# A change to a kernel

A Trainium2 kernel in raw Bass. Each change is traced through the code before it is run; then its result is given, and at the end why.

## The inputs

From the reference program:

~~~python
D_MODEL = 1024
BATCH = 1
SEQ = 512
DEPTH = 1
D_MIX = D_MODEL
ATTN_HEAD_DIM = 64
ATTN_HEADS = (D_MIX // 2) // ATTN_HEAD_DIM
ATTN_KV_HEADS = 2
ATTN_WIDTH = ATTN_HEADS * ATTN_HEAD_DIM
ATTN_KV_WIDTH = ATTN_KV_HEADS * ATTN_HEAD_DIM
WINDOW = 128
BLOCK = 128
ROPE_THETA = 10000.0
GLA_HEADS = 4
GLA_WIDTH = D_MIX - ATTN_WIDTH
GLA_DV = GLA_WIDTH // GLA_HEADS
GLA_DK = GLA_DV // 2
GLA_QK_WIDTH = GLA_HEADS * GLA_DK
GLA_GATE_RANK = 16
GLA_GATE_TAU = 16.0
GLA_CHUNK = 64
D_FF = 2816
PLE_DIM = 256
EPS = 1e-6
IN_SIZES = (ATTN_WIDTH, ATTN_KV_WIDTH, ATTN_KV_WIDTH,
            GLA_QK_WIDTH, GLA_QK_WIDTH, GLA_WIDTH, GLA_GATE_RANK, GLA_WIDTH)
D_IN = sum(IN_SIZES)
DEPTH_2 = 2
CHUNK = 64
Q_BLOCK = 128
ROPE_THETA_2 = 500000.0
ROPE_FRACTION = 4
NORM_EPS = 1e-6
N_MIXERS = 2
DIFF_HEAD_DIM = 64
DIFF_HEADS = D_MODEL // (2 * DIFF_HEAD_DIM)
DIFF_V_DIM = 2 * DIFF_HEAD_DIM
DSA_HEAD_DIM = 64
DSA_HEADS = D_MODEL // DSA_HEAD_DIM
DSA_Q_RANK = D_MODEL // 4
def setup_inputs(seed=0):
    out = dict(first_inputs(seed))
    for name, value in second_inputs(seed + 1).items():
        if name != "x":
            out[name + "_2"] = value
    return out
def setup_inputs(seed=0):
    import zlib
    import numpy as np
    out = dict(_drawn_inputs(seed))
    spreads = {}
    factors = {'q_norm': 7.131,
     'k_norm': 6.378,
     'attn_sinks': 7.237,
     'gla_b_gate': 2.745,
     'ple_gate_norm': 4.716,
     'norm_mix_2': 2.681,
     'norm_mlp_2': 2.733,
     'diff_q_norm_2': 5.074,
     'diff_k_norm_2': 5.011,
     'diff_lam_k1_2': 6.801,
     'diff_subln_2': 4.07,
     'dsa_cq_norm_2': 7.723,
     'dsa_q_norm_2': 8.0,
     'dsa_k_norm_2': 8.0}
    for name, (base, spread) in spreads.items():
        noise = np.random.default_rng([zlib.crc32(name.encode()), seed]).standard_normal(out[name].shape)
        drawn = base * np.exp(spread * noise) if base else spread * noise
        out[name] = __import__('jax').numpy.asarray(drawn.astype(out[name].dtype))
    for name, factor in factors.items():
        out[name] = (out[name] * factor).astype(out[name].dtype)
    return out
~~~

## The kernel

This version passes the check below. Parts that the changes do not touch are left out, as marked.

~~~python
from contextlib import ExitStack
import math
import numpy as np
import concourse.bass as bass
from concourse import mybir
F32 = mybir.dt.float32
F32R = mybir.dt.float32r
BF16 = mybir.dt.bfloat16
I32 = mybir.dt.int32
U8 = mybir.dt.uint8
ALU = mybir.AluOpType
ACT = mybir.ActivationFunctionType
AX = mybir.AxisListType
P = 128
D = 1024
S = 512
KT = D // P
NT = S // P
BC = 256
EPS = 1e-6
BIG = 1e30
# ... lines 22 to 38 left out
def constants():
# ... lines 40 to 42 left out
    sel = np.zeros((P, 3, 46), np.float32)
# ... lines 44 to 65 left out
    first = np.where(kj < P, -BIG, band).astype(np.float32)
# ... lines 67 to 78 left out
    at, n = {}, 0
# ... lines 80 to 97 left out
def program(nc, io, out):
    at = plan()
    NB = at["end"]
    ctx = ExitStack()
    with ctx:
# ... lines 103 to 105 left out
        def sem(name):
            if name not in sems:
                sems[name] = ctx.enter_context(nc.semaphore(name))
            return sems[name]
# ... lines 110 to 116 left out
        KB = KT * S * 4
# ... lines 118 to 125 left out
        xg2_hi, xg2_lo, h2_hi, h2_lo, free_x2, free_h2 = h_hi, h_lo, xg_hi, xg_lo, free_h, free_x
# ... lines 127 to 129 left out
        rstd_tok = sb("rstd_tok", [P, NT])
        buf_a = sb("buf_a", [P, 2, S])
        buf_b = sb("buf_b", [P, 2, S])
        buf_c = sb("buf_c", [P, 2, S])
# ... lines 134 to 136 left out
        sq = alias("sq", [P, 2, S], F32, 4 * KB + 2 * S * 4)
        rs_hi = alias("rs_hi", [P, S], F32R, 4 * KB + S * 4)
        rs_part = nc.alloc_sbuf_tensor_at("rs_part", [P, 2, P], F32R, offset=buf_d_at)
        rs_sq = sb("rs_sq", [P, P])
# ... lines 141 to 148 left out
        gcol = sb("gcol", [P, 8])
        ident = sb("ident", [P, P])
        ident_bf = sb("ident_bf", [P, P], BF16)
        sel = sb("sel", [P, 3, 46])
# ... lines 153 to 157 left out
        eps = sb("eps", [P, 1])
        one = sb("one", [P, 1])
        sm = sb("sm", [P, 96])
        sums3 = sb("sums3", [P, 2, 8])
        recip3 = sb("recip3", [P, 2, 8])
        rs_q = sb("rs_q", [P, NT, 2 * KT])
# ... lines 164 to 176 stand in the diff
        PACK = {"dq": 0, "dk": 2, "qi": 4, "kx": 5, "sq": 6, "sk": 8}
        def packed(r):
            return sem(f"rope_in{r % 2}"), 32 * (r // 2 + 1) - (16 if r % 2 and r >= PACK["kx"] else 0)
        def turned_back(r):
# ... lines 181 to 194 left out
        def hi(e, c, j=0):
            if c >= NB:
                return
            e.wait_ge(sem(f"landed{c % 2}"), 16 * j + 16 * (c // 2 + 1))
            if c >= 2:
                e.wait_ge(sem("pe_blk"), 2 * j + (c - 1))
            n = used(c)
            e.activation(w_hi[:, c % 2, 0:n], w_raw[:, c % 2, 0:n], ACT.Copy).then_inc(sem("hi_done"), 1)
        def lo(e, c, j=0):
            if c >= NB:
                return
            e.wait_ge(sem("hi_done"), 2 * j + (c + 1))
            n = used(c)
            e.tensor_tensor(w_lo[:, c % 2, 0:n], w_raw[:, c % 2, 0:n], w_hi[:, c % 2, 0:n].bitcast(F32),
                            ALU.subtract).then_inc(sem("lo_done"), 1)
        def two(c, m):
            return bank[2 * (c % 2) + m]
# ... lines 212 to 221 left out
        gq = arena[:, 3584:4608].rearrange("p (k t) -> p k t", t=S)
# ... lines 223 to 230 left out
        v2 = arena[:, 4096:8192].rearrange("p (n f) -> p n f", n=NT)
        q2 = free_h2[:, 0:KT, :]
# ... lines 233 to 235 left out
        cq = free_h2[:, 0:2, :]
        kw = free_h2[:, 2, :]
        index_score = [None, free_h2[:, 13, :], free_h2[:, 12, :], free_h2[:, 14:16, 256:512]]
        p0 = [b[:, :, :] for b in (buf_c, buf_d)]
# ... lines 240 to 272 left out
        GN = {
            "gq": dict(tiles=[(aq[:, t, :], t, t, gcol[:, 0:1]) for t in range(4)] + [(ak, 4, 4, gains[:, G_KN:G_KN + 1])],
                       pairs=[aq[:, 0:2, :], aq[:, 2:4, :], ak.unsqueeze(1)], sel=0),
            "dq": dict(tiles=[(q2[:, t, :], q2[:, t, :], t, gcol[:, 1:2]) for t in range(KT)], sel=0,
                       pairs=[q2[:, 2 * i:2 * i + 2, :] for i in range(4)]),
            "dk": dict(tiles=[(k2[:, t, :], k2[:, t, :], t, gains[:, G_DK:G_DK + 1]) for t in range(KT)], sel=0,
                       pairs=[k2[:, 2 * i:2 * i + 2, :] for i in range(4)]),
            "kx": dict(tiles=[(kw, ki, 0, None)], pairs=[kw.unsqueeze(1)], sel=0),
            "sk": dict(tiles=[(k2[:, t, :], k2[:, t, :], t, gains[:, G_SK:G_SK + 1]) for t in range(KT)], sel=0,
                       pairs=[k2[:, 2 * i:2 * i + 2, :] for i in range(4)]),
            "sq": dict(tiles=[(None, None, t, None) for t in range(KT)], sel=0,
# ... lines 284 to 297 stand in the diff
            return bank[6 + i % 2]
        def xg(p):
            return (xg_hi, xg_lo) if p < 4 else (xg2_hi, xg2_lo)
        def hidden(p):
            return (h_hi, h_lo) if p < 4 else (h2_hi, h2_lo)
# ... lines 303 to 307 left out
        def _(sp):
# ... lines 309 to 319 left out
            def row(r, src):
# ... lines 321 to 378 left out
                    sp.wait_ge(sem("pe_blk"), at["mix"])
# ... lines 380 to 391 left out
            sp.wait_ge(sem("pe_blk"), at["wout1"] + 1)
# ... lines 393 to 447 left out
            sp.wait_ge(sem("evac"), c + 4)
# ... lines 449 to 490 left out
        def _(pe):
            def mm(out, lhsT, rhs, start=True, stop=True):
                return pe.matmul(out, lhsT, rhs, start=start, stop=stop)
            def mm3(out, w, a, first, last):
                mm(out, w[0], a[0], first, False)
                mm(out, w[0], a[1], False, False)
                return mm(out, w[1], a[0], False, last)
            def begin(c, j=0):
                wait_lo(pe, c, j)
                if c >= 2 or not isinstance(j, int):
                    pe.wait_ge(sem("evac"), 2 * j + (c - 1))
            def wtile(c, k, m, width=P):
                at0 = k * BC + m * P
                return w_hi[:, c % 2, at0:at0 + width], w_lo[:, c % 2, at0:at0 + width]
            def blk(c, j=0, a=(xg_hi, xg_lo), nk=KT, ms=(0, 1), waits={}, after=None):
                begin(c, j)
                for k in range(nk):
                    for s_, v in waits.get(k, ()):
                        pe.wait_ge(s_, v)
                    for m in ms:
                        last = mm3(two(c, m), wtile(c, k, m), (a[0][:, k, :], a[1][:, k, :]), k == 0, k == nk - 1)
                    if k == nk - 1:
                        last.then_inc(sem("pe_blk"), 1)
                    if after:
                        after(k)
            def tok_part(c, m, width, per_bank, after=None, a=(xg_hi, xg_lo), mid=None):
                for t in range(NT):
                    dst = two(c, m + t // per_bank)[:, (t % per_bank) * width:(t % per_bank + 1) * width]
                    ts = slice(t * P, (t + 1) * P)
# ... lines 520 to 524 left out
                        last.then_inc(sem("pe_blk"), 1)
                    if after:
                        after(t)
            def tok_blk(c, after=None, a=(xg_hi, xg_lo), mid=None):
                begin(c)
                tok_part(c, 0, BC, 2, after, a, mid)
# ... lines 531 to 540 left out
            def ffn(name, groups, p, gated, between=None, before_down=None, last_down=None):
                for g, tiles in enumerate(groups):
# ... lines 543 to 556 left out
                    waits = {0: [(sem("h_done"), h0 + tiles // 2 - 1)], tiles - 2: [(sem("h_done"), h0 + tiles // 2)]}
                    c = at[name, g, "down"]
                    if last_down and g == len(groups) - 1:
                        last_down(c, waits)
                        continue
                    with pe.Fori(0, 2) as j:
                        for s in range(2):
                            blk(c + s, j, hidden(p), tiles, waits=waits)
                    if between and g < 2:
                        between(g)
            def gn_stat(name, i):
                d = GN[name]
                pe.wait_ge(*((sem("q_sq"), i + 1) if name == "sq" else use(name, "_sq", i + 1)))
                if i == 0 and use(name, "_rms")[1]:
                    pe.wait_ge(*use(name, "_rms"))
                for j in range(d["pairs"][i].shape[1]):
# ... lines 573 to 579 stand in the diff
                pe.wait_ge(*use("gq", "_nrm", i + 1))
                if i >= 2:
                    pe.wait_ge(*use("gq", "_sin", i - 1))
                mm(bank[4 + i % 2], rot[:], buf_a[:, i % 2, :]).then_inc(use("gq", "_rot")[0], 1)
            def gn_step(name, i, rope=False):
                idx = GN[name]["tiles"][i][2]
                if i == 0:
                    pe.wait_ge(*use(name, "_rs", 1))
                if (name, i) == ("sk", 0):
                    pe.wait_ge(sem("dot_relu"), 24)
                before = use(name, "_nrm", i - 1)
                if before[1] > 0:
                    pe.wait_ge(*before)
                dst = spread_bank(i)
                mm(dst, spread[:, idx * P:(idx + 1) * P], rs_hi[:]).then_inc(use(name, "_bc")[0], 1)
                if rope and i >= 1:
                    rotate(i - 1)
            def rope_turn(r):
                pe.wait_ge(*packed(r))
                if r:
                    pe.wait_ge(sem("rope_sin"), r)
                mm(bank[5], rot[:], buf_a[:, r % 2, :]).then_inc(sem("rope_rot"), 1)
# ... lines 602 to 628 left out
                            last.then_inc(sem("pe_blk"), 1)
# ... lines 630 to 654 left out
            pe.wait_ge(sem("evac"), c + 4)
# ... lines 656 to 663 left out
            def a1_scores(u):
# ... lines 665 to 674 left out
                for b in range(2):
                    n = 2 * (u % 2) + b
                    for half in range(2):
                        hs = slice(HD * half, HD * half + HD)
                        keys = ak if half == kv else ak_swap
                        first = P if n == 0 else 0
# ... lines 681 to 710 left out
            pe.wait_ge(sem("evac"), c + 10)
# ... lines 712 to 787 left out
            def wout(name, p, waits, first=0):
                for i in range(first, 4):
                    blk(at[name] + i, a=hidden(p), waits=waits if i == 0 else {})
# ... lines 791 to 806 left out
            last.then_inc(sem("pe_blk"), 1)
            wout1_half(1, range(4, KT)).then_inc(sem("pe_blk"), 1)
# ... lines 809 to 853 left out
            def diff_k3(k):
                if k == 6:
                    rope_turn(1)
                if k == 7:
                    gn_stat("dk", 2)
            blk(c, a=xg(4), waits=xg_waits(4))
            stats(4)
            blk(c + 1, a=xg(4))
            for i in range(1, 4):
                blk(c + 1 + i, a=xg(4), after=diff_q_stats(i))
            blk(c + 5, a=xg(4), after=diff_k1)
            blk(c + 6, a=xg(4), after=diff_k2)
            blk(c + 7, a=xg(4), after=diff_k3)
# ... lines 867 to 877 stand in the diff
                    if u >= 2:
                        pe.wait_ge(*use(name, "_exp", u - 1))
                    if dsa:
                        if g == 0:
                            pe.wait_ge(sem("kmask_done"), n)
                        if u < 2:
                            pe.wait_ge(sem("evac"), c + 11 + u)
                    elif u in (0, 16):
                        pe.wait_ge(*turned_back(PACK["dk"] + u // 16))
                    for cc in range(2):
                        hs = slice(HD * cc, HD * cc + HD)
                        mm(score_bank(u, cc)[:, 0:w], q2[hs, g, n * P:(n + 1) * P], k2[hs, g, 0:w], True, False)
                    for cc in range(2):
                        dst = score_bank(u, cc)
                        if dsa:
                            last = mm(dst[:, 0:w], ident_bf[:], kmask[:, n - 1, 0:w], False, True)
                        else:
                            last = mm(dst[:, n * P:w], ident_bf[:], chunk_mask, False, True)
                    last.then_inc(use(name, "_s")[0], 1)
# ... lines 897 to 915 left out
                def values(u):
# ... lines 917 to 922 left out
                    elif u % NT == 0 and u >= 2 * NT:
                        pe.wait_ge(*use(name, "_oc", u // NT - 1))
# ... lines 925 to 933 left out
                def spread_sums(q):
# ... lines 935 to 939 left out
                    for i in range(8):
                        cc = i % 2
                        last = mm(bank[7][HD * cc:HD * cc + HD, i // 2 * P:(i // 2 + 1) * P],
                                  recip3[:, q % 2, i:i + 1].to_broadcast([P, HD]), ident[:])
                    last.then_inc(sem("a3_spread"), 1)
# ... lines 945 to 952 stand in the diff
                for u in range(len(units)):
                    if u + 2 < len(units):
                        scores(u + 2)
                    transposes(u)
                    if dsa and u % NT == 3:
# ... lines 958 to 974 stand in the diff
                for hh in heads:
                    u = 8 * (n - 1) + hh
                    if u == 0:
                        pe.wait_ge(*turned_back(PACK["qi"]))
                        pe.wait_ge(*turned_back(PACK["kx"]))
# ... lines 980 to 983 left out
                    mm(bank[6 + u % 2][:, 0:(n + 1) * P], qi[hs, hh // 2, n * P:(n + 1) * P],
                       ki[hs, 0:(n + 1) * P]).then_inc(sem("dots"), 1)
            def up(c, n_tiles, width, after=None):
                begin(c)
                pe.wait_ge(*use("cq", "_out", 2))
                for t in range(n_tiles):
# ... lines 990 to 995 left out
                    last.then_inc(sem("up_mm") if t < n_tiles - 1 else sem("pe_blk"), 1)
# ... lines 997 to 999 left out
                pe.wait_ge(sem("evac"), c + 3)
# ... lines 1001 to 1058 left out
                pe.wait_ge(sem("evac"), c + 10 + 2 * h)
# ... lines 1060 to 1100 left out
            pe.wait_ge(sem("evac"), c + 12)
            pairs_attention("a3", True)
            wout("wout3", 7, {4 * i: [use("a3", "_oc", 5 + i)] for i in range(2)})
            def last_blocks(c, waits):
# ... lines 1105 to 1117 left out
                        pe.wait_ge(sem("evac"), c + 2)
# ... lines 1119 to 1128 left out
                for t in range(NT):
                    dst = last_bank(c + 3, t)[:, 0:BC]
                    ts = slice(t * P, (t + 1) * P)
# ... lines 1132 to 1137 left out
                                pe.wait_ge(sem("evac"), c + 3)
# ... lines 1139 to 1147 left out
        def _(act):
            def a(out_, in_, f, **kw):
                return act.activation(out_, in_, f, **kw)
# ... lines 1151 to 1162 left out
            def ffn(name, groups, p, gated, p_next, between=None, before_down=None):
                stats(p)
                for g, tiles in enumerate(groups):
# ... lines 1166 to 1170 left out
                        act.wait_ge(sem("evac"), 2 * j + (c + 1))
# ... lines 1172 to 1177 left out
                    def square_pair(j, first=False):
                        if first:
                            hi(act, c + 2, j)
                        for s_ in range(2):
                            act.wait_ge(sem("hmul"), 2 * j + (h0 + s_ + 1))
                            a(hidden(p)[0][:, bass.ds(4 * j + 2 * s_, 2), :], buf_d[:], ACT.Copy).then_inc(sem("h_hi_done"), 1)
# ... lines 1184 to 1195 left out
                    for i in range(4):
                        if g == len(groups) - 1 and p_next is not None:
                            act.wait_ge(sem("evac"), c + i + 1)
                            fin(p_next, 2 * i)
                            fin(p_next, 2 * i + 1)
                        hi(act, c + 2 + i)
                    if between and g < 2:
                        between(g)
            def sqrt_table():
# ... lines 1205 to 1218 stand in the diff
                    a(dst[:, o, :], scaled(name, i), ACT.Copy).then_inc(use(name, "_hi")[0], 1)
            def tables(k):
                act.wait_ge(sem("angles"), k + 1)
                a(sin_t[:], sin_t[:], ACT.Sin)
                a(cos_t[:], cos_t[:], ACT.Sin).then_inc(sem("tables"), 1)
            def setup(g):
# ... lines 1225 to 1227 left out
                a(sm[:, 74:76], bank[6][:, 0:2], ACT.Exp).then_inc(sem("lam_exp"), 1)
# ... lines 1229 to 1241 left out
            def a1_exp(u):
                so = 16 * (u % 2)
# ... lines 1244 to 1246 left out
                for i in range(4):
                    a(a1_p(u)[:, i // 2, (i % 2) * 256:(i % 2 + 1) * 256],
                      bank[a1_bank(u) + i // 2][:, (i % 2) * 256:(i % 2 + 1) * 256], ACT.Exp,
                      bias=sm[:, so + 4 + i:so + 5 + i], accum_out=sm[:, so + 8 + i:so + 9 + i])
# ... lines 1251 to 1261 left out
                    act.wait_ge(sem("evac"), c + i + 1)
# ... lines 1263 to 1306 left out
            for hp in range(2):
                act.wait_ge(sem("gla_x"), hp + 1)
                a(cross_of[:, hp, :, 0:4 * P], psum[:, 4 + 2 * hp:6 + 2 * hp, :], ACT.Copy).then_inc(sem("gla_xc"), 1)
            act.wait_ge(sem("gla_x"), 3)
            a(cross_of[:, :, :, 4 * P:6 * P].rearrange("p m h x -> p h m x"),
              psum[:, 2:4, :].rearrange("p h (m x) -> p h m x", m=2), ACT.Copy).then_inc(sem("gla_xc"), 1)
            act.wait_ge(sem("evac"), at["mix"] + 10)
            for m in range(2):
                a(gog[:, 2 * m:2 * m + 2, :], gog[:, 2 * m:2 * m + 2, :], ACT.Silu).then_inc(sem("gog_silu"), 1)
            sqrt_table()
            for i in range(2):
                act.wait_ge(sem("gla_pv"), 2 * i + 2)
                act.wait_ge(sem("gla_oc"), 2 * i + 1)
                gn_square("gla", i)
            gn_rms("gla")
            gn_split("gla", h_hi)
# ... lines 1323 to 1332 stand in the diff
                a(p_hi[:], psum[:, 6:8, :], ACT.Copy).then_inc(sem("p_hi"), 1)
            def embed(g):
                if g == 0:
                    c = at["proj"]
                    act.wait_ge(sem("ssq_done"), 21)
                    for t in range(KT):
                        if t < KT - 1:
                            act.wait_ge(sem("proj_mm"), t + 1)
                        else:
                            act.wait_ge(sem("pe_blk"), c + 1)
                        if t >= 2:
                            act.wait_ge(sem("emb_ssq"), max(1, t - 2))
                        a(sq[:, t % 2, :], emb_bank(t), ACT.Square).then_inc(sem("emb_sq"), 1)
                        done = sem("emb_copied") if t < KT - 1 else sem("evac")
                        a(emb[:, t, :], emb_bank(t), ACT.Copy).then_inc(done, 1)
                    hi(act, c + 2)
                else:
                    act.wait_ge(sem("emb_ms"), 1)
                    a(emb_rms, bank[5], ACT.Sqrt, bias=eps[:]).then_inc(sem("emb_rms"), 1)
                    tables(1)
            ffn("ffn2", GROUPS1, 2, True, 3, between=embed, before_down=p_split)
            stats(3)
            c = at["gate"]
            for i in range(4):
                act.wait_ge(sem("evac"), c + i + 1)
                a(sig[:, 2 * i:2 * i + 2, :], buf_a[:], ACT.Sigmoid).then_inc(sem("sig"), 1)
                hi(act, c + 2 + i)
                for t in (2 * i, 2 * i + 1):
                    act.wait_ge(sem("ple_x"), t + 1)
# ... lines 1362 to 1374 stand in the diff
                    w, so = (units[u][1] + 1) * P, 8 * (u % 4)
                    act.wait_ge(*use(name, "_m", u + 1))
                    if u >= 3:
# ... lines 1378 to 1384 stand in the diff
                                 sm[:, so + 2 + cc:so + 3 + cc])
                    last.then_inc(use(name, "_exp")[0], 1)
                def ptc(u):
# ... lines 1388 to 1391 left out
                    if dsa:
                        last = a(free_x2[:, 8 + 2 * (u % 2):10 + 2 * (u % 2), 0:w], psum[:, 4:6, 0:w], ACT.Copy)
                    else:
                        last = a(free_x2[:, 8 + 2 * (u % 2), 0:w], bank[4 + u % 2][:, 0:w], ACT.Copy)
                    last.then_inc(use(name, "_ptc")[0], 1)
                def out_tile(g):
                    if dsa:
                        act.wait_ge(sem("a3_raw"), g + 1)
                        n, g0 = 1 + g // 2, 4 * (g % 2)
                        a(h2_hi[:, g0:g0 + 4, n * P:(n + 1) * P], buf_c[:, g % 2, :].rearrange("p (a q) -> p a q", q=P),
                          ACT.Copy).then_inc(use(name, "_hi")[0], 1)
                    else:
                        act.wait_ge(*use(name, "_pv", 4 * (g + 1)))
# ... lines 1405 to 1412 stand in the diff
                    if u + 2 < len(units):
                        exp(u + 2)
                    if u % NT == 1 and u > NT:
                        out_tile(u // NT - 1)
                    if dsa and u % NT == 3:
                        act.wait_ge(sem("a3_spread"), u // NT + 1)
# ... lines 1419 to 1431 stand in the diff
            c = at["dsa"]
            stats(6)
            def relus(n, heads=range(8)):
                for hh in heads:
# ... lines 1436 to 1439 left out
                    a(buf_c[:, u % 2, 0:w], bank[6 + u % 2][:, 0:w], ACT.Relu).then_inc(sem("dot_relu"), 1)
            def up_copies(b, n, dst, done=0, between=None):
                for t in range(n):
                    if t < n - 1:
                        act.wait_ge(sem("up_mm"), done + t + 1)
                    else:
                        act.wait_ge(sem("pe_blk"), b + 1)
                    a(dst[:, t, :], pair_bank(b, t), ACT.Copy).then_inc(sem("up_copied") if t < n - 1 else sem("evac"), 1)
                    if between:
                        between(t)
            def v_copies(b, f0):
                act.wait_ge(sem("pe_blk"), b + 1)
                for t in range(NT):
                    last = a(v2[:, t, f0:f0 + BC], two(b, t // 2)[:, (t % 2) * BC:(t % 2 + 1) * BC], ACT.Copy,
                             scale=rstd_tok[:, t:t + 1])
                last.then_inc(sem("evac"), 1)
            hi(act, c + 2)
            act.wait_ge(sem("evac"), c + 1)
# ... lines 1458 to 1462 left out
            act.wait_ge(sem("evac"), c + 3)
# ... lines 1464 to 1468 left out
            act.wait_ge(sem("evac"), c + 5)
# ... lines 1470 to 1472 left out
            act.wait_ge(sem("evac"), c + 6)
# ... lines 1474 to 1480 left out
                    act.wait_ge(sem("pe_blk"), c + 8)
# ... lines 1482 to 1489 left out
                    act.wait_ge(sem("evac"), c + 7)
# ... lines 1491 to 1495 left out
            def first_exp(h):
                act.wait_ge(sem("n0_m"), h + 1)
                for cc in range(2):
                    for g in range(4):
                        i, part = 4 * cc + g, slice(g * P, (g + 1) * P)
                        head = 2 * (4 * h + g) + cc
                        last = a(p0[h][:, cc, part], bank0(h)[:, cc, part], ACT.Exp, scale=rs_q[:, 0, head:head + 1],
                                 bias=sm0[:, 3 * h, i:i + 1], accum_out=sm0[:, 3 * h + 1, i:i + 1])
# ... lines 1504 to 1536 left out
        def _(dve):
# ... lines 1538 to 1546 left out
            def ts(o, x, s1, s2, op0, op1=None):
                if op1 is None:
                    return dve.tensor_scalar(o, x, s1, None, op0)
                return dve.tensor_scalar(o, x, s1, s2, op0, op1)
# ... lines 1551 to 1559 left out
            def evac_scaled(c, dst, j=0, ms=(0, 1)):
                dve.wait_ge(sem("pe_blk"), 2 * j + (c + 1))
                for m in ms:
                    last = tt(dst[:, m, :], two(c, m), rstd[:], ALU.mult)
                last.then_inc(sem("evac"), 1)
            def evac_tok(c, dst, f0):
                dve.wait_ge(sem("pe_blk"), c + 1)
                for t in range(NT):
                    last = ts(dst[:, t, f0:f0 + BC], two(c, t // 2)[:, (t % 2) * BC:(t % 2 + 1) * BC],
                              rstd_tok[:, t:t + 1], None, ALU.mult)
                last.then_inc(sem("evac"), 1)
            def residual(c, i, scale, p_next):
                if c + i == NB - 1:
                    return
                dve.wait_ge(sem("pe_blk"), c + i + 1)
                for m in range(2):
# ... lines 1576 to 1585 stand in the diff
                stats(p)
                for g, tiles in enumerate(groups):
                    c, h0, s0 = at[name, g, "up"], hcount[0], scount[0]
                    hcount[0] += tiles // 2
                    def gated_pair(j, first=False):
                        evac_scaled(c, buf_a, j)
                        lo(dve, c + 2, j)
                        evac_scaled(c + 1, buf_b, j)
                        dve.wait_ge(sem("evac"), 2 * j + (c + 2))
                        dve.wait_ge(sem("silu"), j + (s0 + 1))
                        tt(buf_d[:], buf_b[:], buf_c[:], ALU.mult).then_inc(sem("hmul"), 1)
# ... lines 1597 to 1600 left out
                    def square_pair(j, first=False):
                        if first:
                            lo(dve, c + 2, j)
                        for s_ in range(2):
                            evac_scaled(c + s_, buf_b, j)
                            dve.wait_ge(sem("evac"), 2 * j + (c + s_ + 1))
# ... lines 1607 to 1639 left out
            def gn_scale(name, i):
                z, o, idx, g = GN[name]["tiles"][i]
# ... lines 1642 to 1655 left out
                tiles = GN["gq"]["tiles"]
# ... lines 1657 to 1662 left out
            def rope(r):
                dve.wait_ge(sem("rope_rot"), r + 1)
                if r >= 2:
                    dve.wait_ge(*turned_back(r - 2))
                tt(buf_b[:, r % 2, :], bank[5], sin_t[:], ALU.mult).then_inc(sem("rope_sin"), 1)
                dve.wait_ge(sem("rope_sin"), r + 1)
                dve.wait_ge(sem("rope_cos"), r + 1)
                tt(buf_b[:, r % 2, :], buf_b[:, r % 2, :], buf_a[:, r % 2, :], ALU.add).then_inc(sem("rope_sum"), 1)
            def gn_split(name, dhi, dlo, rsqrt=True):
                if rsqrt:
                    gn_rsqrt(name)
                tiles = GN[name]["tiles"]
                gn_scale(name, 0)
                for i, (z, o, idx, g) in enumerate(tiles):
                    if i >= 3 and i + 1 < len(tiles):
                        dve.wait_ge(*use(name, "_out", i - 2))
                    if i + 1 < len(tiles):
                        gn_scale(name, i + 1)
                    dve.wait_ge(*use(name, "_hi", i + 1))
                    tt(dlo[:, o, :], scaled(name, i), dhi[:, o, :].bitcast(F32), ALU.subtract).then_inc(use(name, "_out")[0], 1)
# ... lines 1683 to 1747 left out
            dve.wait_ge(sem("pe_blk"), c + 3)
# ... lines 1749 to 1751 left out
            last.then_inc(sem("evac"), 1)
            lo(dve, c + 4)
            dve.wait_ge(sem("pe_blk"), c + 4)
            tt(glr, two(c + 3, 0)[0:16, :], rstd[0:16, :], ALU.mult).then_inc(sem("evac"), 1)
# ... lines 1756 to 1821 left out
            def a1_max(h):
                so = 16 * (h % 2)
# ... lines 1824 to 1831 left out
            def a1_norm(h):
                so = 16 * (h % 2)
# ... lines 1834 to 1928 left out
            for i in range(4):
                evac_scaled(c + i, q2[:, 2 * i:2 * i + 2, :])
                lo(dve, c + 2 + i)
            gn_rsqrt("dq")
            dve.wait_ge(sem("tables"), 2)
            for i in range(4):
                evac_scaled(c + 4 + i, k2[:, 2 * i:2 * i + 2, :])
                lo(dve, c + 6 + i)
                for t in (range(4), range(4, 8), (), ())[i]:
                    gn_scale("dq", t)
# ... lines 1939 to 1956 stand in the diff
                        link(ins)
                        ins = tt(sm[:, so:so + 2], sm[:, so:so + 2], rs_q[:, n, 2 * g:2 * g + 2], ALU.mult)
                    ins.then_inc(use(name, "_m")[0], 1)
                def norm(u):
# ... lines 1961 to 1967 stand in the diff
                    if u >= 2:
                        dve.wait_ge(*use(name, "_t", u - 1))
                    stt(d, p1, sm[:, so + 5:so + 6], p0, ALU.mult, ALU.add).then_inc(use(name, "_prob")[0], 1)
# ... lines 1971 to 1973 left out
                def divide(q):
                    dve.wait_ge(*use(name, "_pv", NT * q + 4))
                    dve.wait_ge(sem("a3_rows"), q + 1)
                    if q >= 2:
                        dve.wait_ge(*use(name, "_oc", q - 1))
                    tt(buf_c[:, q % 2, :], bank[6], buf_d[:, q % 2, :], ALU.mult).then_inc(sem("a3_raw"), 1)
                def out_tile(g):
                    dve.wait_ge(*use(name, "_hi", g + 1))
                    n, g0 = 1 + g // 2, 4 * (g % 2)
                    part = slice(n * P, (n + 1) * P)
                    tt(h2_lo[:, g0:g0 + 4, part], buf_c[:, g % 2, :].rearrange("p (a q) -> p a q", q=P),
                       h2_hi[:, g0:g0 + 4, part].bitcast(F32), ALU.subtract).then_inc(use(name, "_oc")[0], 1)
                if early:
# ... lines 1987 to 1996 stand in the diff
                    if dsa and u % NT == 2:
                        recips(u // NT)
                    if dsa and u % NT == 0 and u:
                        divide(u // NT - 1)
                    if dsa and u % NT == 1 and u > NT:
                        out_tile(u // NT - 1)
                    if between:
                        between(u)
# ... lines 2005 to 2011 stand in the diff
            ffn("mlp0", GROUPS2, 5, False, 1.0, 6)
            c = at["dsa"]
            stats(6)
# ... lines 2015 to 2017 left out
            def score_row(n):
                row = index_score[n]
                return (row, row[:, 1, P:2 * P]) if n == 3 else (row[:, 0:(n + 1) * P], row[:, n * P:(n + 1) * P])
            def index_sum(n, between=None):
                w = (n + 1) * P
                sc, last = score_row(n)
                for hh in range(8):
                    u = 8 * (n - 1) + hh
                    dve.wait_ge(sem("dot_relu"), u + 1)
                    if hh == 0:
                        ts(sc, halves(n, buf_c[:, u % 2, 0:w]), widx[:, n, 0:1], None, ALU.mult).then_inc(sem("dot_acc"), 1)
                    else:
                        dve.wait_ge(sem("dot_acc"), u)
                        stt(sc, halves(n, buf_c[:, u % 2, 0:w]), widx[:, n, hh:hh + 1], sc, ALU.mult, ALU.add).then_inc(sem("dot_acc"), 1)
# ... lines 2032 to 2180 left out
                    pool.tensor_tensor(buf_c[:, i % 2, :], buf_a[:, i % 2, :], cos_t[:], ALU.mult).then_inc(use("gq", "_cos")[0], 1)
# ... lines 2182 to 2200 left out
            pool.wait_ge(sem("pe_blk"), at["mix"] + 10)
# ... lines 2202 to 2246 left out
~~~

## The check

Each version is built for the chip and then run in the instruction-level simulator with its race detector on. The run must end, and the outputs must be finite and agree with the reference within bounds. A version can fail by a data race, a semaphore race, a deadlock, NaN or inf, wrong values, a read of memory that it has not written, or a refusal by the build. The simulator fills memory that was never written with NaN and refuses most reads of bytes that still belong to an earlier tile.

## Change 1, to the kernel above

~~~diff
--- before.py
+++ after.py
@@ -164,13 +164,13 @@
         sm0 = sb("sm0", [P, 6, 8])
         psum = ctx.enter_context(nc.psum_tensor("psum", [P, 8, S], F32))
         bank = [psum[:, i, :] for i in range(8)]
-        TILES = {"gq": 5, "gla": 4, "dq": 8, "dk": 8, "sub": 8, "cq": 2, "kx": 1, "sk": 8, "sq": 8}
+        TILES = {"gq": 5, "gla": 4, "dq": 8, "dk": 8, "sua": 4, "sub": 4, "cq": 2, "kx": 1, "sk": 8, "sq": 8}
         def use(name, kind, v=0):
             if name in ("a2", "a3"):
                 per = {"_oc": KT, "_hi": 0}.get(kind, KT * NT)
                 return sem("pairs" + kind), v + (per if name == "a3" else 0)
-            users = {"_hi": ("gla", "sub", "cq"), "_rot": ("gq",), "_sin": ("gq",), "_cos": ("gq",),
-                     "_out": ("gq", "gla", "sub", "cq")}.get(kind, tuple(TILES))
+            users = {"_hi": ("gla", "sua", "sub", "cq"), "_rot": ("gq",), "_sin": ("gq",), "_cos": ("gq",),
+                     "_out": ("gq", "gla", "sua", "sub", "cq")}.get(kind, tuple(TILES))
             each = {"_rms": lambda n: 1, "_rs": lambda n: 1, "_sq": lambda n: (TILES[n] + 1) // 2,
                     "_msq": lambda n: (TILES[n] + 1) // 2}.get(kind, TILES.get)
             return sem("norm" + kind), v + sum(each(n) for n in users[:users.index(name)])
@@ -284,14 +284,18 @@
                        pairs=[sq_sq[:, 2 * i:2 * i + 2, :] for i in range(4)]),
             "gla": dict(tiles=[(gla_o[:, t, :], 4 + t, t, None) for t in range(4)], sel=1,
                         pairs=[psum[:, 4 + 2 * i:6 + 2 * i, :] for i in range(2)]),
-            "sub": dict(tiles=[(q2[:, t, :], t, t, gcol[:, 3:4]) for t in range(KT)], sel=1,
-                        pairs=[q2[:, 2 * i:2 * i + 2, :] for i in range(4)]),
+            "sua": dict(tiles=[(q2[:, t, :], t, t, gcol[:, 3:4]) for t in range(4)], sel=1,
+                        pairs=[q2[:, 2 * i:2 * i + 2, :] for i in range(2)]),
+            "sub": dict(tiles=[(q2[:, 4 + t, :], 4 + t, t, gcol[:, 3:4]) for t in range(4)], sel=1,
+                        pairs=[q2[:, 4 + 2 * i:6 + 2 * i, :] for i in range(2)]),
             "cq": dict(tiles=[(cq[:, t, :], t, 0, gains[:, G_CQ + t:G_CQ + t + 1]) for t in range(2)], sel=2, pairs=[cq]),
         }
         def squares(name, i):
             if name == "sq":
                 return GN[name]["pairs"][i]
-            return (buf_a, buf_b, buf_c, sq)[i] if name == "sub" else sq
+            return {"sua": (buf_a, buf_b), "sub": (buf_c, sq)}.get(name, (sq,) * 4)[i]
+        def stat_rows(name):
+            return bank[5][:, 2 * P:3 * P] if name == "sua" else bank[4][:, 0:P]
         def scaled(name, i):
             return (buf_a, buf_b)[0 if name == "gq" else i // 2 % 2][:, i % 2, :]
         def spread_bank(i):
@@ -573,7 +577,7 @@
                     idx = d["tiles"][2 * i + j][2]
                     first, final = 2 * i + j == 0, 2 * i + j == len(d["tiles"]) - 1
                     for n in range(NT):
-                        last = mm(bank[4][32 * n:32 * n + 32, 0:P], sel[:, d["sel"], 14 - 2 * idx:46 - 2 * idx],
+                        last = mm(stat_rows(name)[32 * n:32 * n + 32, :], sel[:, d["sel"], 14 - 2 * idx:46 - 2 * idx],
                                   squares(name, i)[:, j, n * P:(n + 1) * P], first, final)
                 last.then_inc(use(name, "_msq")[0], 1)
             def rotate(i):
@@ -867,11 +871,10 @@
             tok_blk(c + 8, after=lambda t: gn_stat("dk", 3) if t == 1 else None, a=xg(4))
             tok_blk(c + 9, after=lambda t: gn_step("dk", t), a=xg(4))
             tok_blk(c + 10, after=lambda t: gn_step("dk", 4 + t), mid=lambda t: rope_turn(2) if t == 3 else None, a=xg(4))
-            tok_blk(c + 11, mid=lambda t: rope_turn(3) if t == 3 else None, a=xg(4))
             def pairs_attention(name, dsa, early=False):
                 units = MASK_UNITS if dsa else PAIR_UNITS
                 def score_bank(u, cc):
-                    return bank[2 * ((u + dsa) % 2) + cc]
+                    return bank[2 * ((u + 1) % 2) + cc]
                 def scores(u):
                     g, n = units[u]
                     w = (n + 1) * P
@@ -945,8 +948,6 @@
                 if early:
                     scores(0)
                     return
-                if not dsa:
-                    scores(0)
                 scores(1)
                 if dsa:
                     first_values(1)
@@ -958,17 +959,52 @@
                         spread_sums(u // NT)
                     if u >= 1:
                         values(u - 1)
+                    if not dsa and u == 20:
+                        gn_stat("sua", 0)
+                        gn_stat("sua", 1)
                 values(len(units) - 1)
+            def first_pair(t):
+                if t == 2:
+                    pe.wait_ge(sem("evac"), c + 11)
+                    pairs_attention("a2", False, early=True)
+            tok_blk(c + 11, mid=lambda t: rope_turn(3) if t == 3 else None, a=xg(4), after=first_pair)
             pe.wait_ge(sem("evac"), c + 12)
+            pe.wait_ge(sem("v_half"), 1)
             pe.wait_ge(sem("rope_sin"), 4)
             pairs_attention("a2", False)
-            for i in range(4):
-                gn_stat("sub", i)
-            for i in range(3):
-                gn_step("sub", i)
-            blk(at["wout2"], a=hidden(5), waits={k: [use("sub", "_out", k + 1)] for k in range(KT)},
-                after=lambda k: gn_step("sub", k + 3) if k + 3 < KT else None)
-            wout("wout2", 5, {}, first=1)
+            def wout2_half(i, ks):
+                w = at["wout2"] + i
+                for k in ks:
+                    for m in range(2):
+                        last = mm3(two(w, m), wtile(w, k, m), (h2_hi[:, k, :], h2_lo[:, k, :]), k == 0, k == KT - 1)
+                return last
+            gn_stat("sub", 0)
+            pe.wait_ge(*use("a2", "_oc", 7))
+            gn_step("sua", 0)
+            gn_stat("sub", 1)
+            gn_step("sua", 1)
+            gn_step("sua", 2)
+            begin(at["wout2"])
+            for k in range(4):
+                pe.wait_ge(*use("sua", "_out", k + 1))
+                wout2_half(0, (k,))
+                if k == 0:
+                    gn_step("sua", 3)
+            begin(at["wout2"] + 1)
+            wout2_half(1, (0, 1))
+            gn_step("sub", 0)
+            wout2_half(1, (2,))
+            gn_step("sub", 1)
+            wout2_half(1, (3,))
+            gn_step("sub", 2)
+            for k in range(4, KT):
+                pe.wait_ge(*use("sub", "_out", k - 3))
+                last = wout2_half(0, (k,))
+                if k == 4:
+                    gn_step("sub", 3)
+            last.then_inc(sem("pe_blk"), 1)
+            wout2_half(1, range(4, KT)).then_inc(sem("pe_blk"), 1)
+            wout("wout2", 5, {}, first=2)
             ffn("mlp0", GROUPS2, 5, False)
             c = at["dsa"]
             def dots(n, heads):
@@ -1205,14 +1241,14 @@
                 a(sm[:, 70:71], eps[:], ACT.Sqrt)
             def gn_square(name, i):
                 src = GN[name]["pairs"][i]
-                if name != "sub" and use(name, "_msq", i)[1]:
+                if name not in ("sua", "sub") and use(name, "_msq", i)[1]:
                     act.wait_ge(*use(name, "_msq", i))
                 a(squares(name, i)[:, 0:src.shape[1], :], src, ACT.Square).then_inc(use(name, "_sq")[0], 1)
             def gn_rms(name):
                 act.wait_ge(*use(name, "_msq", len(GN[name]["pairs"])))
                 if use(name, "_rs")[1]:
                     act.wait_ge(*use(name, "_rs"))
-                a(rs_sq[:], bank[4][:, 0:P], ACT.Sqrt, bias=eps[:]).then_inc(use(name, "_rms")[0], 1)
+                a(rs_sq[:], stat_rows(name), ACT.Sqrt, bias=eps[:]).then_inc(use(name, "_rms")[0], 1)
             def gn_split(name, dst):
                 for i, (z, o, idx, g) in enumerate(GN[name]["tiles"]):
                     act.wait_ge(*use(name, "_nrm", i + 1))
@@ -1323,10 +1359,13 @@
             def wout(name, p):
                 c = at[name]
                 for i in range(4):
+                    if name == "wout2" and i == 0:
+                        hi(act, c + 2)
                     act.wait_ge(sem("evac"), c + i + 1)
                     fin(p, 2 * i)
                     fin(p, 2 * i + 1)
-                    hi(act, c + 2 + i)
+                    if name != "wout2" or i:
+                        hi(act, c + 2 + i)
             wout("wout1", 2)
             def p_split():
                 act.wait_ge(sem("p_tr"), 2)
@@ -1362,13 +1401,19 @@
                     fin(4, t)
             c = at["diff"]
             stats(4)
-            for i in range(12):
+            for i in range(11):
                 hi(act, c + 2 + i)
                 if i < 8:
                     act.wait_ge(sem("evac"), c + i + 1)
                     gn_square("dk" if i >= 4 else "dq", i % 4)
                 if i in (3, 7):
                     gn_rms("dk" if i == 7 else "dq")
+            def v_last():
+                act.wait_ge(sem("pe_blk"), c + 12)
+                for t in (2, 3):
+                    last = a(v2[:, t, 3 * BC:4 * BC], two(c + 11, 1)[:, (t % 2) * BC:(t % 2 + 1) * BC], ACT.Copy,
+                             scale=rstd_tok[:, t:t + 1])
+                last.then_inc(sem("v_half"), 1)
             def pairs_attention(name, dsa):
                 units = MASK_UNITS if dsa else PAIR_UNITS
                 def exp(u):
@@ -1378,7 +1423,8 @@
                         act.wait_ge(*use(name, "_t", u - 2))
                     for cc in range(2):
                         g, n = units[u]
-                        last = a(free_x2[:, 2 * (u % 3) + cc, 0:w], bank[2 * ((u + dsa) % 2) + cc][:, 0:w], ACT.Exp,
+                        row = free_h2[:, 8 + cc, 0:w] if not dsa and u == 0 else free_x2[:, 2 * (u % 3) + cc, 0:w]
+                        last = a(row, bank[2 * ((u + 1) % 2) + cc][:, 0:w], ACT.Exp,
                                  scale=rs_q[:, n, 2 * g + cc:2 * g + cc + 1] if dsa else 1.0,
                                  bias=sm[:, so + cc:so + cc + 1],
                                  accum_out=sums3[:, u // NT % 2, 2 * (u % NT) + cc:2 * (u % NT) + cc + 1] if dsa else
@@ -1405,8 +1451,10 @@
                         a(q2[:, g, :], bank[6 + g % 2], ACT.Copy).then_inc(use(name, "_oc")[0], 1)
                         if g % 2:
                             act.wait_ge(*use(name, "_oc", g + 1))
-                            gn_square("sub", g // 2)
+                            gn_square(("sua", "sub")[g // 4], g // 2 % 2)
                 exp(0)
+                if not dsa:
+                    v_last()
                 exp(1)
                 for u, (g, n) in enumerate(units):
                     ptc(u)
@@ -1419,13 +1467,16 @@
                         a(buf_d[:, u // NT % 2, :], bank[7], ACT.Copy).then_inc(sem("a3_rows"), 1)
                     if dsa and u == 0:
                         first_out(1)
-                    if dsa and u == 6:
-                        hi(act, at["dsa"] + 13)
+                    if u == 6:
+                        hi(act, at["dsa" if dsa else "diff"] + 13)
+                    if not dsa and u == 30:
+                        sqrt_table()
                 if not dsa:
-                    sqrt_table()
+                    gn_rms("sua")
                 out_tile(len(units) // NT - 1)
             pairs_attention("a2", False)
             gn_rms("sub")
+            gn_split("sua", h2_hi)
             gn_split("sub", h2_hi)
             wout("wout2", 5)
             ffn("mlp0", GROUPS2, 5, False, 6)
@@ -1576,10 +1627,14 @@
                     t = 2 * i + m
                     last = stt(x_res[:, t, :], two(c + i, m), scale, x_res[:, t, :], ALU.mult, ALU.add)
                 last.then_inc(sem("evac"), 1)
+                split_first = c + i == at["wout2"]
+                if split_first:
+                    lo(dve, c + 2)
                 if p_next is not None:
                     fin(p_next, 2 * i)
                     fin(p_next, 2 * i + 1)
-                lo(dve, c + 2 + i)
+                if not split_first:
+                    lo(dve, c + 2 + i)
             hcount, scount = [0], [0]
             def ffn(name, groups, p, gated, scale, p_next, between=None, before_down=None):
                 hid_hi, hid_lo = hidden(p)
@@ -1939,18 +1994,23 @@
                 if i in (1, 2):
                     rope(i - 1)
             gn_rsqrt("dk")
-            for i in range(4):
+            for i in range(3):
                 evac_tok(c + 8 + i, v2, i * BC)
                 lo(dve, c + 10 + i)
-                for t in (range(4), range(4, 8), (), ())[i]:
+                for t in (range(4), range(4, 8), ())[i]:
                     gn_scale("dk", t)
-                if i in (1, 2):
-                    rope(1 + i)
+                if i == 1:
+                    rope(2)
+            def v_last():
+                dve.wait_ge(sem("pe_blk"), c + 12)
+                for t in (0, 1):
+                    last = ts(v2[:, t, 3 * BC:4 * BC], two(c + 11, 0)[:, t * BC:(t + 1) * BC], rstd_tok[:, t:t + 1], None, ALU.mult)
+                last.then_inc(sem("evac"), 1)
             def pairs_attention(name, dsa, between=None, early=False):
                 units = MASK_UNITS if dsa else PAIR_UNITS
                 def smax(u):
                     g, n = units[u]
-                    w, so, b = (n + 1) * P, 8 * (u % 4), 2 * ((u + dsa) % 2)
+                    w, so, b = (n + 1) * P, 8 * (u % 4), 2 * ((u + 1) % 2)
                     dve.wait_ge(*use(name, "_s", u + 1))
                     ins = dve.tensor_reduce(sm[:, so:so + 2], psum[:, b:b + 2, 0:w], AX.X, ALU.max, negate=True)
                     if dsa:
@@ -1961,7 +2021,7 @@
                     w, so = (units[u][1] + 1) * P, 8 * (u % 4)
                     dve.wait_ge(*use(name, "_exp", u + 1))
                     link(dve.reciprocal(sm[:, so + 4:so + 6], sm[:, so + 2:so + 4]))
-                    p0, p1 = (free_x2[:, 2 * (u % 3) + cc, 0:w] for cc in range(2))
+                    p0, p1 = (free_x2[:, 2 * (u % 3) + cc, 0:w] if u else free_h2[:, 8 + cc, 0:w] for cc in range(2))
                     d = free_x2[:, 6 + u % 2, 0:w]
                     ts(p0, p0, sm[:, so + 4:so + 5], None, ALU.mult)
                     link(tt(sm[:, so + 5:so + 6], sm[:, so + 5:so + 6], gcol[:, 4:5], ALU.mult))
@@ -1987,10 +2047,10 @@
                     smax(0)
                     return
                 if not dsa:
-                    smax(0)
+                    norm(0)
                 smax(1)
                 for u, (g, n) in enumerate(units):
-                    if not dsa:
+                    if not dsa and u:
                         norm(u)
                     if u + 2 < len(units):
                         smax(u + 2)
@@ -2005,7 +2065,11 @@
                 if dsa:
                     divide(len(units) // NT - 1)
                     out_tile(len(units) // NT - 1)
-            pairs_attention("a2", False)
+            pairs_attention("a2", False, early=True)
+            rope(3)
+            v_last()
+            pairs_attention("a2", False, between=lambda u: lo(dve, c + 13) if u == 6 else None)
+            gn_split("sua", h2_hi, h2_lo)
             gn_split("sub", h2_hi, h2_lo)
             for i in range(4):
                 residual(at["wout2"], i, 1.0, 5)
~~~

### Trace

1. The diff, in order.
- `TILES`/`use`: "sub" 8 becomes "sua" 4 + "sub" 4; norm semaphore bases.
- `GN`, `squares`, `stat_rows`: q2 tiles 0-3 and 4-7; "sua" statistics in bank 5 columns 256:384, others in bank 4 columns 0:128.
- `gn_stat`: writes through `stat_rows`.
- PE: score banks become `2*((u+1)%2)`; unit 0 is scored inside `tok_blk(c + 11)`; statistics for sua at u == 20; blocks 0 and 1 of wout2 interleaved.
- ACT: `gn_rms` source, `wout` order of `hi`, V copy split (`v_half`), unit 0's exp row in free_h2 rows 8 and 9, `hi(c+13)` at u == 6, `sqrt_table` at u == 30, two splits.
- DVE: `lo(c+2)` before `fin`, V copy of t 0 and 1, early smax, norm(0) first, rope(3) later, two splits.

2. Do the semaphore bases still agree? `_msq`/`_sq`: (8+1)//2 = 4 before; (4+1)//2 twice = 4 now. `_hi`, `_out`, `_nrm`, `_bc`: 8 = 4+4. `_rms` and `_rs` gain one, and two `gn_rms` and two `gn_rsqrt` calls supply it. "cq", "kx", "sk", "sq" follow in `TILES`, so their bases shift with it. Agrees.

3. Which banks does early unit 0 touch? `score_bank(0,cc)` = banks 2, 3. Block c+11 must own banks 0, 1. In the DSA phase the same formula waits `evac, c + 11` for u = 0, so block c+10 owned banks 2, 3 there and at["dsa"] is odd. `at["diff"]` comes from `plan`, left out; between them lie 12 + 4 blocks and mlp0, whose visible blocks come in twos and fours, so the parity carries over as far as printed. Then c+10 is odd (banks 2, 3), freed by `pe.wait_ge(sem("evac"), c + 11)`, and c+11 stays in 0, 1. Scores do not clear its written bits.

4. Is unit 0's data ready after t = 2? `scores(0)` waits `turned_back(2)`. DVE's rope(2) runs at i == 1, after `evac_tok(c+9)`; its rotation is issued in block c+10 at t == 3, before first_pair. rope(2) itself waits `turned_back(0)`, so q's first half is back too. `evac` c+11 comes from `evac_tok(c+10)`, which needs only block c+10. The SP lines are left out; nothing printed makes this return wait on block c+11. No cycle in printed lines.

5. Early exp row against xg. PE still reads `xg(4)` = h_hi/h_lo, which is free_x2, during t = 3. exp(0) writes free_h2 rows 8, 9 (the xg_lo side), not that region. q2 is rows 0-7. Could k2 lie in rows 8-15? DSA's `out_tile` writes `h2_lo` while later units still read k2 keys, so k2 is elsewhere. exp(1) writes free_x2 rows 2, 3 only after ACT's `v_last` waited `pe_blk, c + 12`; norm(0) writes free_x2 row 6 only after DVE's own wait for the same value. Both writers are behind PE's last read. norm(0) reads rows 8+cc by `if u else`, matching the writer; DSA never calls norm here.

6. V tile and score banks 0, 1. DVE reads bank 0 for t = 0, 1; ACT reads bank 1 for t = 2, 3; different banks, so no collision between them. Columns 3*BC:4*BC for all four t are written. PE waits `evac` c+12 and `v_half` 1 before scores(1) and before values. ACT reaches v_last through exp(0), which needs `_m` 1 from early smax(0), which needs only the early scores. DVE then runs rope(3), whose rotation PE issues in block c+11. `rope_sin` 4 is awaited before bank 5 is reused. Closed.

7. Pipeline trips. DVE: norm(0) (`_exp` 1), smax(1), smax(2)... PE: scores(1), scores(2) waits `_exp` 1, transposes(0). Last: u = 31 scores in banks 0, 1 and u = 30 in 2, 3. Block c+12 is odd, banks 2, 3; values(31) has already passed the exps of both. Free. PE's scores(16) at u = 14 waits `turned_back(3)`, so rope's buf_b is drained before ACT squares into it at its u = 17, behind `_pv` 16.

8. Sua statistics. ACT squares pair 0 at u = 9 into buf_a and pair 1 at u = 17 into buf_b. PE at u = 20 waits for both, after transposes(20) and values(19). Bank 5's reader ptc(19) is done because values(19) consumes its output. The group starts and ends without another start in bank 5. Later starts at u = 21, 23... clear bits but not data, as the Trainium skill's PSUM page states.

9. Does a later transpose overwrite columns 256:384? `ptc` reads `bank[4 + u % 2][:, 0:w]`, w = (n+1)*128. `gn_rms("sua")` reads only after u = 31, so odd units 21 to 31 must have n of 0 or 1. With n = u % 4, unit 23 would have w = 512 and overwrite the sums. `PAIR_UNITS` is left out. The units are looked up in a list, not computed, and the chosen columns fit an order pairing wide even units with narrow odd ones. The printed lines neither establish that order nor the harmful one. This stays open.

10. Sua rms and sub statistics. `gn_stat("sub", 0)` writes bank 4 and waits `_rms` of sua; ACT issues that before out_tile(7), with msq already there. ACT's read is in bank 5, PE's write in bank 4. gn_step sua 0 writes bank 6 after `_oc` 7 (g = 6 read); step 1 writes bank 7 after `gn_stat("sub", 1)`, whose `_sq` follows `_oc` 8. Closed.

11. Split hand-offs. DVE scales sua into buf_a/buf_b after msq 2 through rms. Sub's squares are in buf_c and sq, untouched. rs_hi is rewritten for sub after all four sua spreads were consumed. Does gn_scale("sub",0) overwrite buf_a while a sua subtraction still reads it? It waits `_bc` of sub, and PE issues that step after waiting `_out` 4 of sua. This orders it even with no direct DVE wait. h2_hi rows 0-3 overwrite only q2 tiles already scaled; sub reads tiles 4-7.

12. Wout2 deadlock walk. PE issues sua 0, 1, 2, then waits `_out` 1; DVE needs bc 2 and `_hi` 1. ACT reaches its split after `gn_rms("sub")`, needing `_msq` sub 2 (already issued) and `_rs` of sua. Step 3 follows k = 0, when DVE needs bc 4. Sub 0, 1, 2 come before `_out` sub 1; step 3 after k = 4. Each `_nrm` i-1 is available. Block 0 signals pe_blk before block 1. No cycle.

13. Weight slots. ACT now does hi to c+12, then c+13 at u == 6; DVE lo likewise. begin(wout2+1) waits for c+13's lo. In wout2, `hi(c+2)` waits pe_blk of block 0, and DVE's lo waits hi_done before `fin`. i = 1..3 cover c+3..c+5 once each. Counts are unchanged.

14. Weighing. Waits, aliases and counts close. The riskiest new access is bank 5 columns 256:384, held from u = 20 to `gn_rms("sua")`; its bits are safe by step 8, but its data depends on the unseen unit order. Should odd units be wide, wrong values would follow. The placement fits narrow odd units, so the forecast is a pass, with that doubt kept.

Verdict before the run: it passes the check (chance of passing: 73 in 100).

### Result

The version passed the check. It also gave the right result on a Trainium2 chip.

## Why change 1 passed

A near version failed with a data race:

~~~text
PsumBankConflict: PSUM bank conflict (core 0): PE WRITE(psum) and the earlier Activation READ(psum) both use PSUM bank 5, partitions 0-31, and nothing orders them: the earlier instruction is Activation instruction #468 and engine PE is only synchronized with Activation instructions through #464.
Prior Instruction I-11018 : ACT Activation wait:S[norm_rs]>=4 out=[dt.float32@rs_sq_set:[[128, 128], [1, 128]]] in=[dt.float32@psum_set+2816:[[4096, 128], [1, 128]], dt.float32@eps_set:[[1, 128], [1, 1]], 1, 0] func=ActivationFunctionType.Sqrt  update:S[norm_rms]++1
[cut]
~~~

From that version to this one:

~~~diff
--- before.py
+++ after.py
@@ -1472,5 +1472,6 @@
                     if not dsa and u == 30:
                         sqrt_table()
-                        gn_rms("sua")
+                if not dsa:
+                    gn_rms("sua")
                 out_tile(len(units) // NT - 1)
             pairs_attention("a2", False)
~~~

The place most easily broken is bank 5. It holds the "sua" sums in columns 256:384 and the odd units' transposes, which `ptc` reads from `bank[4 + u % 2][:, 0:w]`. Disjoint columns do not help: the Trainium skill's PSUM page says that two engines collide per bank and 32-partition quadrant.

The near version called `gn_rms("sua")` inside the loop at `u == 30`. The message names that read: offset 2816 = 5*512 + 256, a `Sqrt` into `rs_sq` waiting for `norm_rs` 4, which is `use("sua", "_rs")`. The PE write is not named; likely it is transposes(31), since 31 is odd. PE was synchronized only through Activation #464, while the read was #468.

The kept version puts `if not dsa: gn_rms("sua")` after the loop, so ACT reads after its own `ptc(31)`. That copy must wait for transposes(31), although its wait is among left-out lines. PE's next printed work avoids bank 5: `gn_stat("sub", 0)` writes bank 4 and first waits `use(name, "_rms")`, which includes sua's increment. `gn_step` uses banks 6 and 7, and wout2 uses banks 0 to 3. The sums also survive units 21 to 31 only if the odd ones are at most 256 wide, an order set in the unprinted `PAIR_UNITS`.

The trace in hindsight. Steps 9 and 10 carried the forecast: "`gn_rms("sua")` reads only after u = 31" and the `_rms` wait before bank 4 is written. Step 9 used the late read only to ask about overwritten columns; it never asked what keeps PE's transposes(31) and ACT's read of bank 5 apart, which is the near version's fault. The pass settles step 9's open doubt for this kernel: the sums were not spoiled, so the odd units after 20 were narrow enough. Steps 3 and 4 rested on the left-out `plan` and SP lines, step 8 on the left-out waits of `values`, and step 11 on the left-out body of `gn_scale`; the run shows no fault there.

To carry over. When statistics are parked in spare columns of a PSUM bank that another pipeline still uses, check that the engine reading them is ordered against every later write to that bank and quadrant, beyond checking that the columns are disjoint.
